# Re-pacing the input-projection phase: load order, filter network timing, and the row-scale broadcast and attention norm moved across interleaved chains

A Trainium2 kernel in Tile, reviewed for correctness before it was run.

## The reference

~~~python
import math
import jax, jax.numpy as jnp
from jax import lax
import numpy as np
D_MODEL = 2048
BATCH = 1
SEQ = 256
DEPTH = 1
HYENA_WIDTH = 1024
CONV_WIDTH = 3
FILTER_EMB_DIM = 33
FILTER_HIDDEN = 64
DECAY_TARGET = 1e-2
FAST_DECAY_PCT = 0.3
SLOW_DECAY_PCT = 1.5
DECAY_SHIFT = 0.05
N_HEADS = 8
QK_NOPE_DIM = 128
QK_ROPE_DIM = 64
V_HEAD_DIM = 128
Q_LORA_RANK = 512
KV_LORA_RANK = 256
ROPE_THETA = 10000.0
Q_BLOCK = 128
ATTN_WIDTH = N_HEADS * V_HEAD_DIM
MIX_WIDTH = HYENA_WIDTH + ATTN_WIDTH
IN_PROJ_WIDTH = 3 * HYENA_WIDTH + Q_LORA_RANK + KV_LORA_RANK + QK_ROPE_DIM
D_FF = 5632
NORM_EPS = 1e-6
kernel_name = "hybrid_hyena_mla_convffn_sandwich"
def _rmsnorm(x, gain):
    xf = x.astype(jnp.float32)
    y = xf * lax.rsqrt(jnp.mean(xf * xf, axis=-1, keepdims=True) + NORM_EPS)
    return (y * gain.astype(jnp.float32)).astype(x.dtype)
def _dwconv_centred(x, w, b):
    k = w.shape[0]
    half = k // 2
    s = x.shape[1]
    xp = jnp.pad(x, ((0, 0), (half, half), (0, 0)))
    return sum(xp[:, j:j + s] * w[j] for j in range(k)) + b
def _position_features(L):
    t = jnp.linspace(0.0, 1.0, L, dtype=jnp.float32)[:, None]
    bands = (FILTER_EMB_DIM - 1) // 2
    w = 2.0 * math.pi * jnp.arange(L, dtype=jnp.float32) / L
    f = jnp.linspace(1e-4, bands - 1, bands, dtype=jnp.float32)
    ang = w[:, None] * f[None, :]
    return t, jnp.concatenate([t, jnp.cos(ang), -jnp.sin(ang)], axis=-1)
def _implicit_filters(t, z, w1, b1, fr1, w2, b2, fr2, w3):
    f32 = jnp.float32
    L = t.shape[0]
    h = jnp.sin(fr1.astype(f32) * (z @ w1.astype(f32) + b1.astype(f32)))
    h = jnp.sin(fr2.astype(f32) * (h @ w2.astype(f32) + b2.astype(f32)))
    h = h @ w3.astype(f32)
    max_decay = math.log(DECAY_TARGET) / FAST_DECAY_PCT
    min_decay = math.log(DECAY_TARGET) / SLOW_DECAY_PCT
    deltas = jnp.abs(jnp.linspace(min_decay, max_decay, HYENA_WIDTH, dtype=f32))
    window = jnp.exp(-t * deltas[None, :]) + DECAY_SHIFT
    h = h.reshape(L, 2, HYENA_WIDTH) * window[:, None, :]
    h_fwd, h_bwd = h[:, 0], h[:, 1]
    return jnp.concatenate([h_fwd, jnp.zeros((1, HYENA_WIDTH), f32), h_bwd[1:][::-1]], axis=0)
def _bidir_long_conv(u, k2, bias):
    L = u.shape[1]
    n = 2 * L
    uf = jnp.fft.rfft(u.astype(jnp.float32), n=n, axis=1)
    kf = jnp.fft.rfft(k2, n=n, axis=0)
    y = jnp.fft.irfft(uf * kf[None], n=n, axis=1)[:, :L]
    return (y + u.astype(jnp.float32) * bias.astype(jnp.float32)).astype(u.dtype)
def _rope(x, cos, sin):
    x1, x2 = jnp.split(x, 2, axis=-1)
    return x * cos + jnp.concatenate([-x2, x1], axis=-1) * sin
def _mla(c_q, c_kv, k_pe, q_norm_gain, w_uq, kv_norm_gain, w_ukv, cos, sin):
    B, S, _ = c_q.shape
    dqk = QK_NOPE_DIM + QK_ROPE_DIM
    q = (_rmsnorm(c_q, q_norm_gain) @ w_uq).reshape(B, S, N_HEADS, dqk)
    q_nope, q_pe = q[..., :QK_NOPE_DIM], q[..., QK_NOPE_DIM:]
    kv = (_rmsnorm(c_kv, kv_norm_gain) @ w_ukv).reshape(B, S, N_HEADS, QK_NOPE_DIM + V_HEAD_DIM)
    k_nope, v = kv[..., :QK_NOPE_DIM], kv[..., QK_NOPE_DIM:]
    q_pe = _rope(q_pe, cos[:, None, :], sin[:, None, :])
    k_pe = _rope(k_pe, cos, sin)
    q = jnp.concatenate([q_nope, q_pe], axis=-1)
    k = jnp.concatenate([k_nope, jnp.broadcast_to(k_pe[:, :, None, :], (B, S, N_HEADS, QK_ROPE_DIM))], axis=-1)
    scale = dqk ** -0.5
    nb = S // Q_BLOCK
    qb = q.reshape(B, nb, Q_BLOCK, N_HEADS, dqk).transpose(1, 0, 2, 3, 4)
    def attend(q_blk):
        s = jnp.einsum('bqhd,bkhd->bhqk', q_blk, k).astype(jnp.float32) * scale
        p = jax.nn.softmax(s, axis=-1).astype(v.dtype)
        return jnp.einsum('bhqk,bkhd->bqhd', p, v)
    o = lax.map(attend, qb)
    return o.transpose(1, 0, 2, 3, 4).reshape(B, S, ATTN_WIDTH)
def setup_inputs(seed: int = 0) -> dict:
    key = jax.random.key(seed)
    ks = jax.random.split(key, 32)
    f32 = jnp.float32
    def nrm(k, shape, scale):
        return jax.random.normal(k, shape, f32) * scale
    def gain(k, n):
        return 1.0 + 0.05 * jax.random.normal(k, (DEPTH, n), f32)
    return {
        "x": nrm(ks[0], (BATCH, SEQ, D_MODEL), 1.0),
        "pre_mix_gain": gain(ks[1], D_MODEL),
        "w_in": nrm(ks[2], (DEPTH, D_MODEL, IN_PROJ_WIDTH), D_MODEL ** -0.5),
        "hyena_conv_w": nrm(ks[3], (DEPTH, CONV_WIDTH, 3 * HYENA_WIDTH), CONV_WIDTH ** -0.5),
        "hyena_conv_b": nrm(ks[4], (DEPTH, 3 * HYENA_WIDTH), 0.02),
        "filt_w1": nrm(ks[5], (DEPTH, FILTER_EMB_DIM, FILTER_HIDDEN), FILTER_EMB_DIM ** -0.5),
        "filt_b1": nrm(ks[6], (DEPTH, FILTER_HIDDEN), 0.02),
        "filt_freq1": 1.0 + 0.1 * jax.random.normal(ks[7], (DEPTH, FILTER_HIDDEN), f32),
        "filt_w2": nrm(ks[8], (DEPTH, FILTER_HIDDEN, FILTER_HIDDEN), FILTER_HIDDEN ** -0.5),
        "filt_b2": nrm(ks[9], (DEPTH, FILTER_HIDDEN), 0.02),
        "filt_freq2": 1.0 + 0.1 * jax.random.normal(ks[10], (DEPTH, FILTER_HIDDEN), f32),
        "filt_w3": nrm(ks[11], (DEPTH, FILTER_HIDDEN, 2 * HYENA_WIDTH), FILTER_HIDDEN ** -0.5),
        "hyena_bias": nrm(ks[12], (DEPTH, HYENA_WIDTH), 0.5),
        "q_norm_gain": gain(ks[13], Q_LORA_RANK),
        "w_uq": nrm(ks[14], (DEPTH, Q_LORA_RANK, N_HEADS * (QK_NOPE_DIM + QK_ROPE_DIM)), Q_LORA_RANK ** -0.5),
        "kv_norm_gain": gain(ks[15], KV_LORA_RANK),
        "w_ukv": nrm(ks[16], (DEPTH, KV_LORA_RANK, N_HEADS * (QK_NOPE_DIM + V_HEAD_DIM)), KV_LORA_RANK ** -0.5),
        "hyena_out_gain": gain(ks[17], HYENA_WIDTH),
        "attn_out_gain": gain(ks[18], ATTN_WIDTH),
        "w_out": nrm(ks[19], (DEPTH, MIX_WIDTH, D_MODEL), MIX_WIDTH ** -0.5),
        "post_mix_gain": gain(ks[20], D_MODEL),
        "pre_ffn_gain": gain(ks[21], D_MODEL),
        "w_up": nrm(ks[22], (DEPTH, D_MODEL, 2 * D_FF), D_MODEL ** -0.5),
        "ffn_conv_w": nrm(ks[23], (DEPTH, CONV_WIDTH, D_FF), CONV_WIDTH ** -0.5),
        "ffn_conv_b": nrm(ks[24], (DEPTH, D_FF), 0.02),
        "w_down": nrm(ks[25], (DEPTH, D_FF, D_MODEL), D_FF ** -0.5),
        "post_ffn_gain": gain(ks[26], D_MODEL),
    }
def reference(x, pre_mix_gain, w_in, hyena_conv_w, hyena_conv_b, filt_w1, filt_b1, filt_freq1,
              filt_w2, filt_b2, filt_freq2, filt_w3, hyena_bias, q_norm_gain, w_uq, kv_norm_gain,
              w_ukv, hyena_out_gain, attn_out_gain, w_out, post_mix_gain, pre_ffn_gain, w_up,
              ffn_conv_w, ffn_conv_b, w_down, post_ffn_gain):
    B, S, _ = x.shape
    pos = jnp.arange(S, dtype=jnp.float32)
    inv_freq = 1.0 / (ROPE_THETA ** (jnp.arange(0, QK_ROPE_DIM, 2, dtype=jnp.float32) / QK_ROPE_DIM))
    ang = pos[:, None] * inv_freq[None, :]
    ang = jnp.concatenate([ang, ang], axis=-1)
    cos = jnp.cos(ang).astype(x.dtype)
    sin = jnp.sin(ang).astype(x.dtype)
    t, z = _position_features(S)
    h = x
    for l in range(DEPTH):
        xn = _rmsnorm(h, pre_mix_gain[l])
        proj = xn @ w_in[l]
        o1 = 3 * HYENA_WIDTH
        o2 = o1 + Q_LORA_RANK
        o3 = o2 + KV_LORA_RANK
        xh, c_q, c_kv, k_pe = proj[..., :o1], proj[..., o1:o2], proj[..., o2:o3], proj[..., o3:]
        xh = _dwconv_centred(xh, hyena_conv_w[l], hyena_conv_b[l])
        x0 = xh[..., :HYENA_WIDTH]
        x1 = xh[..., HYENA_WIDTH:2 * HYENA_WIDTH]
        v = xh[..., 2 * HYENA_WIDTH:]
        k2 = _implicit_filters(t, z, filt_w1[l], filt_b1[l], filt_freq1[l], filt_w2[l], filt_b2[l],
                               filt_freq2[l], filt_w3[l])
        y_hyena = x0 * _bidir_long_conv(x1 * v, k2, hyena_bias[l])
        y_attn = _mla(c_q, c_kv, k_pe, q_norm_gain[l], w_uq[l], kv_norm_gain[l], w_ukv[l], cos, sin)
        mixed = jnp.concatenate([_rmsnorm(y_hyena, hyena_out_gain[l]),
                                 _rmsnorm(y_attn, attn_out_gain[l])], axis=-1) @ w_out[l]
        h = h + _rmsnorm(mixed, post_mix_gain[l])
        hn = _rmsnorm(h, pre_ffn_gain[l])
        gu = hn @ w_up[l]
        g = _dwconv_centred(gu[..., :D_FF], ffn_conv_w[l], ffn_conv_b[l])
        u = gu[..., D_FF:]
        f = (jax.nn.gelu(g, approximate=True) * u) @ w_down[l]
        h = h + _rmsnorm(f, post_ffn_gain[l])
    return h
_drawn_inputs = setup_inputs
def setup_inputs(seed=0):
    import zlib
    import numpy as np
    out = dict(_drawn_inputs(seed))
    spreads = {}
    factors = {'hyena_conv_b': 2.808, 'filt_b1': 3.223, 'ffn_conv_b': 5.011}
    for name, (base, spread) in spreads.items():
        noise = np.random.default_rng([zlib.crc32(name.encode()), seed]).standard_normal(out[name].shape)
        drawn = base * np.exp(spread * noise) if base else spread * noise
        out[name] = __import__('jax').numpy.asarray(drawn.astype(out[name].dtype))
    for name, factor in factors.items():
        out[name] = (out[name] * factor).astype(out[name].dtype)
    return out
~~~

## The kernel before

This version passed the check below.

Parts that the change does not touch are left out, as marked.

~~~python
import math
from contextlib import ExitStack
import numpy as np
import concourse.bacc as bacc
import concourse.bass as bass
import concourse.tile as tile
from concourse import mybir
from concourse.bass_utils import run_bass_kernel_spmd
from concourse.masks import make_identity
F32 = mybir.dt.float32
F32R = mybir.dt.float32r
AF = mybir.ActivationFunctionType
ALU = mybir.AluOpType
AX = mybir.AxisListType
P = 128
D = 2048
S = 256
KD = D // P
HW = 1024
NH = 8
RQ = 512
RKV = 256
ROPE = 64
DFF = 5632
NF = DFF // P
EPS = 1e-6
EMB = 33
FH = 64
SCALE = (128 + ROPE) ** -0.5
MAGIC = 12582912.0
# ... lines 31 to 33 left out
PI_LO = 3.1415925
V_PREMIX = 0
V_HCW = 16
V_HCB = 88
V_HBIAS = 112
V_QG = 120
V_KVG = 124
V_HG = 126
V_AG = 134
V_FCW = 142
V_FCB = 274
V_ALL = 318
def _body(ctx, tc, a):
# ... lines 47 to 49 left out
    const = ctx.enter_context(tc.tile_pool(name="const", bufs=1))
    wp = ctx.enter_context(tc.tile_pool(name="wp", bufs=4))
    psA = ctx.enter_context(tc.tile_pool(name="psA", bufs=2, space=bass.MemoryType.PSUM))
    psB = ctx.enter_context(tc.tile_pool(name="psB", bufs=3, space=bass.MemoryType.PSUM))
    psC = ctx.enter_context(tc.tile_pool(name="psC", bufs=3, space=bass.MemoryType.PSUM))
    def acc(name):
        return psA.tile([P, 512], F32, tag="acc", name=name)
    def mi(name):
        return psB.tile([P, 512], F32, tag="mi", name=name)
    def mj(name):
        return psC.tile([P, 512], F32, tag="mj", name=name)
    vec = const.tile([P, V_ALL], F32, name="vec")
    ident = const.tile([P, P], F32, name="ident")
    ones = const.tile([P, P], F32, name="ones")
    neghalf = const.tile([P, 1], F32, name="neghalf")
    def vc(i):
        return vec[:, i : i + 1]
    def split(dst, src):
        nc.scalar.copy(dst[0], src)
        nc.vector.tensor_sub(dst[1], src, dst[0].bitcast(F32))
    def split_scaled(hi, lo, src, g):
        ins = box["act"] = nc.scalar.activation(hi, src, AF.Copy, scale=g)
        box["dve"] = nc.vector.scalar_tensor_tensor(lo, src, g, hi.bitcast(F32), op0=ALU.mult, op1=ALU.subtract)
        return ins
    def mm3(ps, lh, ll, rh, rl, first, last):
        ins = nc.tensor.matmul(ps, lhsT=lh, rhs=rh, start=first, stop=False)
        nc.tensor.matmul(ps, lhsT=lh, rhs=rl, start=False, stop=False)
        nc.tensor.matmul(ps, lhsT=ll, rhs=rh, start=False, stop=last)
        return ins
    def wmm(ps, wh, wl, xt, first, last):
        nc.tensor.matmul(ps, lhsT=wh, rhs=xt, start=first, stop=False)
        nc.tensor.matmul(ps[:, :, 0, :], lhsT=wl, rhs=xt[:, :, 0, :], start=False, stop=last)
    def wm3(ps, wh, wl, xt, first, last):
        nc.tensor.matmul(ps, lhsT=wh, rhs=xt[:, :, 0, :], start=first, stop=False)
        nc.tensor.matmul(ps, lhsT=wh, rhs=xt[:, :, 1, :], start=False, stop=False)
        nc.tensor.matmul(ps, lhsT=wl, rhs=xt[:, :, 0, :], start=False, stop=last)
    def as4(ps):
        return ps.rearrange("p (b j t) -> p b j t", b=2, j=2)
    def join(dst, ps4, pool, tag, name, eng):
        d = dst.rearrange("p (b t) -> p b t", b=2)
        if eng is nc.vector:
            lo = pool.tile([P, 2, P], F32, tag=tag, name=name, bufs=2)
            nc.scalar.copy(lo, ps4[:, :, 1, :])
            nc.vector.tensor_add(d, ps4[:, :, 0, :], lo)
        else:
            both = pool.tile([P, 2, 2, P], F32, tag=tag, name=name, bufs=1)
            nc.scalar.copy(both, ps4)
            nc.gpsimd.tensor_tensor(d, both[:, :, 0, :], both[:, :, 1, :], op=ALU.add)
    def load(src, n, name):
        raw = wp.tile([P, 1024], F32, tag="raw", name=name)
        nc.sync.dma_start(raw[:, :n], src)
        return raw
    def split_w(raw, n, name, pool=None, cut=None):
        pool = pool or wp
        h = pool.tile([P, 1024], F32R, tag="wh", name=name + "h")
        l = pool.tile([P, 1024], F32R, tag="wl", name=name + "l")
        box["cast"] = nc.scalar.copy(h[:, :n], raw[:, :n])
        for e, o in ((nc.vector, slice(0, cut or n)), (nc.gpsimd, slice(cut or n, n))):
            if o.start < n:
                box["lo"] = e.tensor_tensor(l[:, o], raw[:, o], h[:, o].bitcast(F32), op=ALU.subtract)
        return h, l
    def stage(src, n, name, pool=None, cut=None):
        return split_w(load(src, n, name), n, name, pool, cut)
    def rms_scale(ss, n, name, pool, bufs=4):
        v = pool.tile([P, 1], F32, tag="rv", name=name + "v", bufs=bufs)
        nc.vector.tensor_scalar(v, ss, 1.0 / n, EPS, op0=ALU.mult, op1=ALU.add)
        r = pool.tile([P, 1], F32, tag="rr", name=name + "r", bufs=bufs)
        nc.gpsimd.tensor_tensor(r, v, neghalf, op=ALU.pow)
        return r
    def bcast_rows(ps, r, b, pool, nm):
        dg = pool.tile([P, P], F32, tag="dg", name=f"dg{nm}{b}", bufs=2)
        nc.vector.tensor_scalar(dg, ident, r, None, op0=ALU.mult)
        nc.tensor.matmul(ps[:, b * P : (b + 1) * P], lhsT=ones, rhs=dg, start=True, stop=True)
    chains = []
    box = {}
    def pause(n):
        for _ in range(n):
            yield
    def turn():
        for c in list(chains):
            if next(c, False) is False:
                chains.remove(c)
    make_identity(nc, ident)
    l_stack = es()
    yp = l_stack.enter_context(tc.tile_pool(name="yp", bufs=1, side="left"))
    spec = l_stack.enter_context(tc.tile_pool(name="spec", bufs=1, side="left"))
    xTp = l_stack.enter_context(tc.tile_pool(name="xTp", bufs=1, side="left"))
    xT = [xTp.tile([P, 2, 2, P], F32R, name=f"xT{k}") for k in range(KD)]
    ya = [yp.tile([P, S], F32, name=f"ya{i}") for i in range(8)]
    yh = [yp.tile([P, S], F32, name=f"yh{i}") for i in range(8)]
    sqa = yp.tile([P, S], F32, name="sqa")
    sqh = yp.tile([P, S], F32, name="sqh")
    rbx = yp.tile([P, S], F32, name="rbx")
    rope = yp.tile([P, 2, 2, ROPE], F32, name="rope")
    tabk = spec.tile([P, 2, 2, P], F32, name="tabk")
    tabf = [spec.tile([P, 2, 2, P], F32R, name=f"tabf{i}") for i in range(2)]
    tabi = spec.tile([P, 2, 2, P], F32, name="tabi")
    h2 = spec.tile([P, S], F32R, name="h2")
    pre_stack = es()
    pre = pre_stack.enter_context(tc.tile_pool(name="pre", bufs=1, side="right"))
    x = a["x"]
    zT = pre.tile([EMB, S], F32, name="zT")
    fv = pre.tile([P, 4], F32, name="fv")
    fw1 = pre.tile([EMB, P], F32, name="fw1")
    fw2 = pre.tile([FH, P], F32, name="fw2")
    nc.vector.memset(ones, 1.0)
    nc.vector.memset(neghalf, -0.5)
    sqx = pre.tile([P, S], F32, name="sqx")
    xraw = pre.tile([P, KD, 2, P], F32, name="xraw")
    def load_xT(k0, k1):
        nc.sync.dma_start(xraw[:, k0:k1].rearrange("p k b t -> p k (b t)"), a["xT"][:, k0:k1])
    def split_x(k):
# ... lines 162 to 164 left out
    pk = [acc("pk0"), mi("pk1")]
    rx = []
    def square_x(k):
        src = xraw[:, k].rearrange("p b t -> p (b t)")
        if k == 0:
            nc.scalar.activation(sqx, src, AF.Square)
        else:
            t = pre.tile([P, S], F32, tag="sqt", name=f"sqx{k}", bufs=2)
            with tc.issue_after(box["cast"].ins):
                nc.scalar.activation(t, src, AF.Square)
            nc.gpsimd.tensor_tensor(sqx, sqx, t, op=ALU.add)
    def row_scales():
        for k in range(KD):
            square_x(k)
            if k > 2:
                yield
        ps = mj("ssx")
        for b in range(2):
            nc.tensor.matmul(ps[:, b : b + 1], lhsT=sqx[:, b * P : (b + 1) * P], rhs=ones[:, 0:1],
                             start=True, stop=True)
        for b in range(2):
            rx.append(rms_scale(ps[:, b : b + 1], D, f"rx{b}", yp))
        yield
        prb = mj("prb")
        for b in range(2):
            bcast_rows(prb, rx[b], b, pre, "x")
        nc.scalar.copy(rbx, prb[:, :S])
    def sin_layer(ps, i, name, h):
        arg = pre.tile([P, S], F32, tag="sarg", name=name + "a")
        nc.vector.tensor_scalar(arg, ps, fv[:, 2 * i : 2 * i + 1], fv[:, 2 * i + 1 : 2 * i + 2],
                                op0=ALU.add, op1=ALU.mult)
        kk = pre.tile([P, S], F32, tag="skk", name=name + "k")
        nc.vector.tensor_scalar(kk, arg, 1.0 / (2 * math.pi), MAGIC, op0=ALU.mult, op1=ALU.add)
        nc.vector.tensor_scalar(kk, kk, -MAGIC, None, op0=ALU.add)
        for c in (C1, C2, C3):
            nc.vector.scalar_tensor_tensor(arg, kk, -c, arg, op0=ALU.mult, op1=ALU.add)
        nc.vector.tensor_scalar(arg, arg, PI_LO, -PI_LO, op0=ALU.min, op1=ALU.max)
        nc.scalar.activation(h, arg, AF.Sin)
    def filter_net():
        yield
        for t, nm in ((zT, "zT"), (fw1, "filt_w1"), (fv, "fvec"), (fw2, "filt_w2")):
            nc.sync.dma_start(t, a[nm])
        yield from pause(7)
        p1 = mj("f1")
        nc.tensor.matmul(p1[:, :S], lhsT=fw1, rhs=zT, start=True, stop=True)
        h1 = pre.tile([P, S], F32, name="h1")
        sin_layer(p1[:, :S], 0, "s1", h1)
        nc.sync.dma_start(rope, a["rope"])
        raw = pre.tile([P, 512], F32, name="tab_f")
        nc.sync.dma_start(raw, a["tab_f"])
        for t, nm in ((tabk, "tab_k"), (tabi, "tab_i")):
            nc.sync.dma_start(t.rearrange("p a b c -> p (a b c)"), a[nm])
        yield from pause(3)
        p2 = mj("f2")
        nc.tensor.matmul(p2[:, :S], lhsT=fw2, rhs=h1[:FH], start=True, stop=True)
        hf = pre.tile([P, S], F32, name="hf")
        sin_layer(p2[:, :S], 1, "s2", hf)
        hh = pre.tile([P, S], F32R, name="hh")
        nc.scalar.copy(hh, hf)
        nc.scalar.copy(h2[:FH], hf[:FH])
        nc.vector.tensor_sub(h2[FH:], hf[FH:], hh[FH:].bitcast(F32))
        yield
        split([t.rearrange("p a b c -> p (a b c)") for t in tabf], raw)
        yield
    raws = {}
    def load_wm(k):
        raws[k] = load(a["w_mla"][k], 832, f"wm{k}")
    load_xT(0, 1)
    nc.scalar.dma_start(vec, a["vec"])
    load_wm(0)
    warm = pre.tile([P, 1], F32, name="warm")
    nc.scalar.copy(warm, neghalf)
    for _ in range(11):
        nc.tensor.matmul(pk[1][:, :P], lhsT=ones, rhs=ones, start=True, stop=True)
    load_wm(1)
    load_xT(1, 4)
    load_wm(2)
    load_wm(3)
    load_xT(4, 8)
    split_x(0)
    chains.extend([row_scales(), filter_net()])
    wm = {}
    for k in range(KD):
        if k >= 4:
            load_wm(k)
        with tc.issue_after(evac[k].ins):
            wm[k] = split_w(raws[k], 832, f"wm{k}")
        if k + 1 < KD:
            with tc.issue_after(box["cast"].ins), tc.issue_after(box["lo"].ins):
                split_x(k + 1)
        wh, wl = wm[k]
        for b in range(2):
            for ps, c0, c1 in ((pq[b], 0, 512), (pk[b], 512, 832)):
                box["mla"] = mm3(ps[:, : c1 - c0], xT[k][:, b, 0, :], xT[k][:, b, 1, :],
                                 wh[:, c0:c1], wl[:, c0:c1], k == 0, k == KD - 1)
        if k in (1, 4):
            load_xT(8 + 4 * (k // 4), 12 + 4 * (k // 4))
        turn()
    assert not chains
    pre_stack.close()
    hy = l_stack.enter_context(tc.tile_pool(name="hy", bufs=1, side="left"))
    at_stack = es()
    at = at_stack.enter_context(tc.tile_pool(name="at", bufs=1, side="right"))
    cT = [at.tile([P, 2, 2, P], F32R, name=f"cT{k}") for k in range(6)]
    kpr = [[at.tile([P, S], F32R, name=f"kpr{h}{j}") for j in range(2)] for h in range(2)]
    def rotate(dst, src, b, n, pool):
        cosv = rope[:, b, 0, :].unsqueeze(1).to_broadcast((P, n, ROPE))
        sin1 = rope[:, b, 1, 0:32].unsqueeze(1).to_broadcast((P, n, 32))
        sin2 = rope[:, b, 1, 32:64].unsqueeze(1).to_broadcast((P, n, 32))
        t = pool.tile([P, n, ROPE], F32, tag="rot", name="rot", bufs=2)
        nc.vector.tensor_tensor(dst, src, cosv, op=ALU.mult)
        nc.vector.tensor_tensor(t[:, :, 0:32], src[:, :, 32:64], sin1, op=ALU.mult)
        nc.vector.tensor_tensor(t[:, :, 32:64], src[:, :, 0:32], sin2, op=ALU.mult)
        nc.vector.tensor_add(dst, dst, t)
    def latents():
        lat = []
        for b in range(2):
            tq = at.tile([P, 512], F32, tag="p", name=f"latq{b}", bufs=2)
            tk = at.tile([P, 320], F32, tag="qs", name=f"latk{b}", bufs=2)
            nc.scalar.activation(tq, pq[b], AF.Copy, scale=rx[b])
            nc.scalar.activation(tk, pk[b][:, 0:320], AF.Copy, scale=rx[b])
            lat.append((tq, tk))
        rr = []
        krs = []
        for b in range(2):
            tq, tk = lat[b]
            ss = [at.tile([P, 1], F32, tag="lss", name=f"lss{b}{i}", bufs=4) for i in range(2)]
            j = at.tile([P, 512], F32, tag="qT0", name=f"lj{b}")
            nc.scalar.activation(j, tq, AF.Square, accum_out=ss[0])
            j = at.tile([P, 512], F32, tag="kT0", name=f"lj2{b}")
            nc.scalar.activation(j[:, 0:256], tk[:, 0:256], AF.Square, accum_out=ss[1])
            rr.append((rms_scale(ss[0], RQ, f"rq{b}", at), rms_scale(ss[1], RKV, f"rk{b}", at)))
        for b in range(2):
            tq, tk = lat[b]
            nc.vector.tensor_scalar(tq, tq, rr[b][0], None, op0=ALU.mult)
            nc.vector.tensor_scalar(tk[:, 0:256], tk[:, 0:256], rr[b][1], None, op0=ALU.mult)
            kr = at.tile([P, 2, 2 * ROPE], F32, tag="kr", name=f"kr{b}", bufs=2)
            nc.gpsimd.memset(kr, 0.0)
            rotate(kr[:, 0:1, 0:ROPE], tk[:, 256:320].unsqueeze(1), b, 1, at)
            nc.vector.tensor_copy(kr[:, 1, ROPE:], kr[:, 0, 0:ROPE])
            krs.append(kr)
        yield from pause(2)
        def turn_c(ps, ks):
            for b in range(2):
                tq, tk = lat[b]
                for j, k in enumerate(ks):
                    nc.tensor.transpose(ps[j // 2][:, (j % 2) * S + b * P : (j % 2) * S + (b + 1) * P],
                                        (tq if k < 4 else tk)[:, k % 4 * P : (k % 4 + 1) * P], ident)
            for j, k in enumerate(ks):
                src = ps[j // 2][:, (j % 2) * S : (j % 2 + 1) * S].rearrange("p (b t) -> p b t", b=2)
                split_scaled(cT[k][:, :, 0, :], cT[k][:, :, 1, :], src, vc(V_QG + k))
        turn_c([mi("cps0"), mi("cps1")], range(4))
        yield from pause(2)
        turn_c([mi("cps2")], (4, 5))
        kpT = mi("kpT")
        for b in range(2):
            for h in range(2):
                nc.tensor.transpose(kpT[:, h * S + b * P : h * S + (b + 1) * P], krs[b][:, h, :], ident)
        for h in range(2):
            split(kpr[h], kpT[:, h * S : (h + 1) * S])
        yield
    def attn_q(g):
        wh, wl = stage(a["w_uqn"][g], 1024, f"wuq{g}")
        qT = [at.tile([P, 512], F32R, tag=f"qT{j}", name=f"qT{g}{j}") for j in range(2)]
# ... lines 329 to 335 left out
    def attn_rope(gg):
# ... lines 337 to 344 left out
        for b in range(2):
            qs = at.tile([P, S], F32, tag="qrs", name=f"qrs{gg}{b}", bufs=2)
# ... lines 347 to 350 left out
    def attn_kv(g):
        wkv = stage(a["w_ukv"][g], 1024, f"wkv{g}")
        kT = [at.tile([P, 512], F32R, tag=f"kT{j}", name=f"kT{g}{j}") for j in range(2)]
        v = at.tile([P, 512], F32, tag="v", name=f"v{g}", bufs=2)
# ... lines 355 to 362 left out
        for b in range(2):
            for k in range(2):
                o = k * 512 + 256
                mm3(vps[:, b * S : (b + 1) * S], cT[4 + k][:, b, 0, :], cT[4 + k][:, b, 1, :],
                    wkv[0][:, o : o + 256], wkv[1][:, o : o + 256], k == 0, k == 1)
        nc.scalar.copy(v, vps)
        return kT, v
    def attn_turn(g, qss):
        qr = [at.tile([P, S], F32R, tag=f"qr{j}", name=f"qr{g}{j}") for j in range(2)]
        rT = mi(f"qrT{g}")
        for b in range(2):
            nc.tensor.transpose(rT[:, b * P : (b + 1) * P], qss[b][:, (g % 2) * P : (g % 2 + 1) * P], ident)
        split(qr, rT[:, 0:S])
        return qr
    def attn_scores(g, h, qT, qr, kT):
        sc = mi(f"sc{g}{h}")
        for b in range(2):
            o = sc[:, b * S : (b + 1) * S]
            c = h * S + b * P
            mm3(o, qT[0][:, c : c + P], qT[1][:, c : c + P],
                kT[0][:, h * S : (h + 1) * S], kT[1][:, h * S : (h + 1) * S], True, False)
            mm3(o, qr[0][:, b * P : (b + 1) * P], qr[1][:, b * P : (b + 1) * P],
                kpr[h][0], kpr[h][1], False, True)
        mx = at.tile([P, 2], F32, tag="mx", name=f"mx{g}{h}", bufs=2)
        nc.vector.reduce_max(mx, sc.rearrange("p (b k) -> p b k", b=2), axis=AX.X)
        nc.vector.tensor_scalar(mx, mx, -SCALE, None, op0=ALU.mult)
        p = at.tile([P, 2, S], F32, tag="p", name=f"p{g}{h}", bufs=2)
        sm = at.tile([P, 2], F32, tag="sm", name=f"sm{g}{h}", bufs=2)
# ... lines 391 to 397 left out
    def attn_pT(g, h, p):
# ... lines 399 to 403 left out
        ph = at.tile([P, 512], F32, tag=f"ph{h}", name=f"ph{g}{h}", bufs=2)
# ... lines 405 to 444 left out
    def square_sum(dst, y, i, nm):
        if i == 0:
            nc.scalar.activation(dst, y, AF.Square)
        else:
            t = yp.tile([P, S], F32, tag="sqt", name=f"sq{nm}{i}", bufs=2)
            nc.scalar.activation(t, y, AF.Square)
            nc.gpsimd.tensor_tensor(dst, dst, t, op=ALU.add)
    def conv3(dst, src, wv, bv):
        nc.scalar.activation(dst, src, AF.Identity, bias=vc(bv), scale=vc(wv + 1))
        nc.vector.scalar_tensor_tensor(dst[:, 1:], src[:, : S - 1], vc(wv), dst[:, 1:],
                                       op0=ALU.mult, op1=ALU.add)
        nc.vector.scalar_tensor_tensor(dst[:, : S - 1], src[:, 1:], vc(wv + 2), dst[:, : S - 1],
                                       op0=ALU.mult, op1=ALU.add)
    cv = {}
    def filt_load(i):
        w3 = hy.tile([P, 512], F32, tag="w3", name=f"w3{i}")
        for half in range(2):
            nc.sync.dma_start(w3[half * FH : (half + 1) * FH], a["w3"][i])
        wins = []
        for par in range(2):
            win = hy.tile([P, 512], F32, tag=f"win{par}", name=f"win{i}{par}")
# ... lines 466 to 468 left out
    def filt_w(i, w3):
        w3h, w3l = [hy.tile([P, 512], F32R, tag=f"uT{j}", name=f"w3{i}{j}") for j in range(2)]
        nc.scalar.copy(w3h, w3)
        nc.vector.tensor_sub(w3l, w3, w3h.bitcast(F32))
        return w3h, w3l
    def filt_time(i, w3h, w3l, wins):
        hls = []
        for par in range(2):
            ph = mj(f"h3{i}{par}")
            hp = h2[:, par * P : (par + 1) * P]
            nc.tensor.matmul(ph, lhsT=hp, rhs=w3h, start=True, stop=False)
            nc.tensor.matmul(ph, lhsT=hp, rhs=w3l, start=False, stop=True)
            hw = hy.tile([P, 2, S], F32, tag=f"p{1 + par}", name=f"hw{i}{par}")
            nc.vector.tensor_mul(hw.rearrange("p d c -> p (d c)"), ph, wins[par])
            sd = hy.tile([P, 2, S], F32, tag=f"PM{par}", name=f"sd{i}{par}")
# ... lines 484 to 487 left out
    def filt_freq(i, hls):
        eo = []
        for par in range(2):
            ps = mj(f"K{i}{par}")
            for cs in range(2):
                nc.tensor.matmul(ps[:, cs * S : (cs + 1) * S], lhsT=tabk[:, par, cs, :],
                                 rhs=hls[par][:, cs, :], start=True, stop=True)
            eo.append(ps)
        o = hy.tile([P, 512], F32, tag="p1", name=f"Ko{i}")
        nc.scalar.mul(o, eo[1], 1.0 / S)
        K = [hy.tile([P, 2, S], F32, tag=f"K{ft}", name=f"K{i}{ft}") for ft in range(2)]
        for ft, op in ((0, ALU.add), (1, ALU.subtract)):
            nc.vector.scalar_tensor_tensor(K[ft].rearrange("p c n -> p (c n)"), eo[0], 1.0 / S, o,
                                           op0=ALU.mult, op1=op)
        return K
    def hyena_tail(i, gi, c, ps):
        z = hy.tile([P, S], F32, tag="z", name=f"z{i}{gi}{c}", bufs=2)
        nc.vector.tensor_mul(z, ps, rbx)
        t = hy.tile([P, S], F32, tag=f"cv{gi}{c}", name=f"cv{i}{gi}{c}", bufs=2 if gi == 1 else 1)
        ch = (1, 2, 0)[gi] * 8 + 2 * i + c
        conv3(t, z, V_HCW + 3 * ch, V_HCB + ch)
        cv[i, gi, c] = t
        if gi == 1:
            nc.vector.tensor_tensor(t, t, cv[i, 0, c], op=ALU.mult)
    def conv_turn(i):
        uT = [hy.tile([P, 2, S], F32R, tag=f"uT{j}", name=f"uT{i}{j}") for j in range(2)]
        pt = mj(f"uTp{i}")
        for par in range(2):
            for c in range(2):
                nc.tensor.transpose(pt[:, par * S + c * P : par * S + (c + 1) * P],
                                    cv[i, 1, c].rearrange("p (t e) -> p e t", e=2)[:, par, :], ident)
        split([t.rearrange("p a b -> p (a b)") for t in uT], pt)
        return uT
    def conv_freq(i, uT, K):
        eo = []
        for par in range(2):
            ps = mj(f"AB{i}{par}")
            for cs in range(2):
                mm3(ps[:, cs * S : (cs + 1) * S], tabf[0][:, par, cs, :], tabf[1][:, par, cs, :],
                    uT[0][:, par, :], uT[1][:, par, :], True, True)
            eo.append(ps)
        o = hy.tile([P, 512], F32, tag="p1", name=f"ABo{i}")
        nc.scalar.copy(o, eo[1])
        PM = [hy.tile([P, 2, S], F32, tag=f"PM{ft}", name=f"PM{i}{ft}") for ft in range(2)]
        for ft, op in ((0, ALU.add), (1, ALU.subtract)):
            nc.vector.tensor_tensor(PM[ft].rearrange("p c n -> p (c n)"), eo[0], o, op=op)
        for ft in range(2):
            p1 = hy.tile([P, 2, S], F32, tag="p1", name=f"p1{i}{ft}")
            p2 = hy.tile([P, 2, S], F32, tag="p2", name=f"p2{i}{ft}")
            nc.vector.tensor_tensor(p1, PM[ft], K[ft][:, 0:1, :].to_broadcast((P, 2, S)), op=ALU.mult)
            nc.vector.tensor_tensor(p2, PM[ft], K[ft][:, 1:2, :].to_broadcast((P, 2, S)), op=ALU.mult)
            nc.vector.tensor_tensor(PM[ft][:, 0, :], p1[:, 0, :], p2[:, 1, :], op=ALU.subtract)
            nc.vector.tensor_tensor(PM[ft][:, 1, :], p1[:, 1, :], p2[:, 0, :], op=ALU.add)
        return PM
    def conv_halves(i, PM):
        Y = []
        for par, op in ((0, ALU.add), (1, ALU.subtract)):
            w = hy.tile([P, 2, S], F32, tag=f"Y{par}", name=f"W{i}{par}")
# ... lines 546 to 548 left out
    def conv_back(i, Y):
        ps = mj(f"yc{i}")
        for par in range(2):
            for cs in range(2):
                nc.tensor.matmul(ps[:, par * S : (par + 1) * S], lhsT=tabi[:, par, cs, :],
                                 rhs=Y[par][:, cs, :], start=cs == 0, stop=cs == 1)
        yc = hy.tile([P, 2, S], F32, tag="w3", name=f"ycs{i}")
        nc.scalar.copy(yc.rearrange("p e c -> p (e c)"), ps)
        return yc
    def conv_gate(i, yc):
        pt = mj(f"ycT{i}")
        for c in range(2):
            for par in range(2):
                nc.tensor.transpose(pt[:, c * S + par * P : c * S + (par + 1) * P],
                                    yc[:, par, c * P : (c + 1) * P], ident)
        for c in range(2):
# ... lines 565 to 567 left out
            nc.vector.scalar_tensor_tensor(uv, uv, vc(V_HBIAS + n),
                                           pt[:, c * S : (c + 1) * S].rearrange("p (e t) -> p e t", e=2),
                                           op0=ALU.mult, op1=ALU.add)
            nc.vector.tensor_tensor(yh[n], u, cv[i, 2, c], op=ALU.mult)
            square_sum(sqh, yh[n], n, "h")
    gated = []
    def gate_chain(i, yc):
        yield
        while (i, 2, 1) not in cv:
            yield
        conv_gate(i, yc)
        gated.append(i)
    def hyena_chain():
        w3, wins = filt_load(0)
        yield
        w3s = filt_w(0, w3)
        yield from pause(2)
        hls = filt_time(0, *w3s, wins)
        yield from pause(2)
        K = filt_freq(0, hls)
        uT = None
        for i in range(4):
            yield
            if uT is None:
                while (i, 1, 1) not in cv:
                    yield
                yield from pause(2)
                uT = conv_turn(i)
            yield from pause(2)
            PM = conv_freq(i, uT, K)
            uT = None
# ... lines 599 to 601 left out
            Y = conv_halves(i, PM)
            if i < 3:
                w3s = filt_w(i + 1, w3)
            yield from pause(3)
            chains.append(gate_chain(i, conv_back(i, Y)))
            if i < 3:
                yield
                hls = filt_time(i + 1, *w3s, wins)
                yield from pause(3)
                K = filt_freq(i + 1, hls)
                if (i + 1, 1, 1) in cv:
                    uT = conv_turn(i + 1)
        while len(gated) < 4:
            yield
        yield from pause(2)
        yield from channel_norm(sqh, yh, V_HG, mix[8:16], "h", mj)
    def channel_norm(sq, ys, gv, mix, nm, ps):
        rb = ps(f"rb{nm}")
        ps = ps(f"css{nm}")
        for b in range(2):
            nc.tensor.matmul(ps[:, b : b + 1], lhsT=sq[:, b * P : (b + 1) * P], rhs=ones[:, 0:1],
                             start=True, stop=True)
        r = [rms_scale(ps[:, b : b + 1], 1024, f"rn{nm}{b}", mixp) for b in range(2)]
        yield
        if nm == 'a':
            yield
        for b in range(2):
            bcast_rows(rb, r[b], b, mixp, "n" + nm)
        for i in range(8):
            nc.vector.scalar_tensor_tensor(ys[i], ys[i], vc(gv + i), rb[:, 0:S], op0=ALU.mult, op1=ALU.mult)
            split((mix[i][:, 0, :], mix[i][:, 1, :]), ys[i])
    mix_stack = es()
    def attention_chain():
        nonlocal mixp, mix
        yield from latents()
        yield from attention()
        yield from pause(2)
        at_stack.close()
        mixp = mix_stack.enter_context(tc.tile_pool(name="mixp", bufs=1, side="right"))
        mix = [mixp.tile([P, 2, S], F32R, name=f"mix{k}") for k in range(KD)]
        yield from channel_norm(sqa, ya, V_AG, mix[0:8], "a", mi)
    mixp = mix = None
    att = attention_chain()
    chains += [att, hyena_chain()]
    next(att)
    order = [(0, 0), (0, 1), (1, 0), (0, 2), (1, 1), (2, 0),
             (2, 1), (1, 2), (3, 0), (3, 1), (2, 2), (3, 2)]
    for i, gi in order:
        for c in range(2):
            ps = acc(f"hi{i}{gi}{c}")[:, :S]
            for kh in range(2):
                wh, wl = stage(a["w_hy"][i, gi, c, kh], 1024, f"why{i}{gi}{c}{kh}")
                for kk in range(8):
                    k = kh * 8 + kk
                    wm3(ps, wh[:, kk * P : (kk + 1) * P], wl[:, kk * P : (kk + 1) * P], xT[k],
                        k == 0, k == KD - 1)
                if kh == 1:
                    hyena_tail(i, gi, c, ps)
                turn()
    assert att not in chains
    def row_units(wname, nk, half, lT, ps, hold, held):
        for k in range(nk):
            w = stage(a[wname][half, k], 1024, f"{wname}{half}{k}")
            for b in range(2):
                if b == 1 and k >= nk - hold:
                    held.append((k, w))
                    continue
# ... lines 669 to 674 left out
    def row_finish(ps, half, b, c, gain, tmp, ssq, pool):
        o = half * 1024 + c * 512
        n = half * 2 + c
        j = pool.tile([P, 512], F32, tag="junk", name=f"j{half}{b}{c}", bufs=1)
        nc.scalar.activation(j, ps[b][c], AF.Square, accum_out=ssq[b][:, n : n + 1])
        r = None
        with es() as after:
            if n == 3:
                v = pool.tile([P, 1], F32, tag="rv", name=f"rw{b}v", bufs=4)
                ins = nc.vector.tensor_scalar(v, ssq[b][:, 3:4], 1.0 / D, box.pop(f"part{b}"),
                                              op0=ALU.mult, op1=ALU.add)
                r = pool.tile([P, 1], F32, tag="rr", name=f"rw{b}r", bufs=4)
                nc.gpsimd.tensor_tensor(r, v, neghalf, op=ALU.pow)
                after.enter_context(tc.issue_after(ins.ins))
            nc.vector.tensor_mul(tmp[b][:, o : o + 512], ps[b][c], gain[:, o : o + 512])
        if n == 2:
            part = pool.tile([P, 1], F32, tag="rp", name=f"rp{b}", bufs=2)
            nc.vector.reduce_sum(part, ssq[b][:, 0:3], axis=AX.X)
            nc.vector.tensor_scalar(part, part, 1.0 / D, EPS, op0=ALU.mult, op1=ALU.add)
            box[f"part{b}"] = part
        return r
    def row_banks(half, nm):
        new = ((mj, mj), (mj, mi)) if half else ((acc, acc), (mi, mi))
        return [[new[b][c](f"{nm}{b}{c}") for c in range(2)] for b in range(2)]
    def row_r(ssq, n, nm, pool):
        ss = pool.tile([P, 1], F32, tag="rss", name=nm + "ss", bufs=2)
        nc.vector.reduce_sum(ss, ssq, axis=AX.X)
        return rms_scale(ss, n, nm, pool)
    psw = row_banks(0, "wo0")
    units = row_units("w_out", KD, 0, mix, psw, 0, None)
    for _ in range(8):
        next(units)
        turn()
    while chains:
        turn()
    l_stack.close()
    hp = ctx.enter_context(tc.tile_pool(name="hp", bufs=1, side="left"))
    h = [hp.tile([P, D], F32, name=f"h{b}") for b in range(2)]
    rb2 = hp.tile([P, S], F32, name="rb2")
    hn_stack = es()
    hnp = hn_stack.enter_context(tc.tile_pool(name="hnp", bufs=1, side="left"))
    hnTq = [hnp.tile([P, 4, 2, 2, P], F32R, name=f"hnT{c}") for c in range(4)]
    hnT = [hnTq[k // 4][:, k % 4] for k in range(KD)]
    pm_stack = es()
    pm = pm_stack.enter_context(tc.tile_pool(name="pm", bufs=1, side="left"))
    up0 = pm_stack.enter_context(tc.tile_pool(name="up0", bufs=4, side="left"))
    gbm = pm.tile([P, D], F32, name="gbm")
    nc.gpsimd.dma_start(gbm, a["post_mix_gain"].partition_broadcast(P))
    gbn = pm.tile([P, D], F32, name="gbn")
# ... lines 724 to 726 left out
    tmp = [pm.tile([P, D], F32, name=f"tmp{b}") for b in range(2)]
    ssq = [pm.tile([P, 4], F32, name=f"ssq{b}") for b in range(2)]
    ss2 = [pm.tile([P, 4], F32, name=f"ss2{b}") for b in range(2)]
# ... lines 730 to 734 left out
    def post_mix(b, r1):
        for c in range(4):
            o = slice(c * 512, (c + 1) * 512)
            nc.vector.scalar_tensor_tensor(h[b][:, o], tmp[b][:, o], r1, h[b][:, o],
                                           op0=ALU.mult, op1=ALU.add)
            hg = tmp[b][:, o]
            nc.gpsimd.tensor_tensor(hg, h[b][:, o], gbn[:, o], op=ALU.mult)
            pt = (mj if c % 2 and b == 0 else mi)(f"hT{b}{c}")
            for i in range(4):
                nc.tensor.transpose(pt[:, i * P : (i + 1) * P], hg[:, i * P : (i + 1) * P], ident)
            pt = pt.rearrange("p (k t) -> p k t", k=4)
            hi, lo = hnTq[c][:, :, b, 0, :], hnTq[c][:, :, b, 1, :]
            box[b, c, 0] = box["act"] = nc.scalar.copy(hi, pt)
            box[b, c, 1] = nc.vector.tensor_sub(lo, pt, hi.bitcast(F32))
            yield
    def squares2(b):
        for c in range(4):
            j = pm.tile([P, 512], F32, tag="junk", name=f"j2{b}{c}", bufs=1)
            with tc.issue_after(box["act"].ins):
                nc.scalar.activation(j, h[b][:, c * 512 : (c + 1) * 512], AF.Square,
                                     accum_out=ss2[b][:, c : c + 1])
    HOLD = 4
# ... lines 757 to 764 left out
    for i, (c, (k, w)) in enumerate((c, kw) for c in range(2) for kw in held):
        row_emit(psw[1][c], mix, k, 1, w, c, KD)
        if i == HOLD - 1:
            row_finish(psw, 1, 1, 0, gbm, tmp, ssq, pm)
        if i % 2 and i > 4:
            next(chain, None)
    r1 = row_finish(psw, 1, 1, 1, gbm, tmp, ssq, pm)
    mix_stack.close()
    fpa_stack = es()
    fq = fpa_stack.enter_context(tc.tile_pool(name="fq", bufs=2, side="right"))
    fpa = fpa_stack.enter_context(tc.tile_pool(name="fpa", bufs=1, side="right"))
    NFA = 12
    fT = [fpa.tile([P, 2, S], F32R, name=f"fT{k}") for k in range(NFA)]
    def up_tail(n, pg, pu):
        g = fq.tile([P, S], F32, tag="g", name=f"g{n}")
        u = fq.tile([P, S], F32, tag="u", name=f"u{n}")
        join(g, pg, fq, "jl", f"jg{n}", nc.vector)
        nc.gpsimd.tensor_tensor(g, g, rb2, op=ALU.mult)
        join(u, pu, fq, "jl", f"ju{n}", nc.vector)
        nc.gpsimd.tensor_tensor(u, u, rb2, op=ALU.mult)
        t = fq.tile([P, S], F32, tag="t", name=f"t{n}")
# ... lines 786 to 819 left out
    for n in range(1, NF):
        if n == 4:
            fpb = fpa_stack.enter_context(tc.tile_pool(name="fpb", bufs=1, side="right"))
            fT += [fpb.tile([P, 2, S], F32R, name=f"fT{k}") for k in range(NFA, NF)]
# ... lines 824 to 839 left out
    fin = ctx.enter_context(tc.tile_pool(name="fin", bufs=1, side="left"))
    gbf = fin.tile([P, D], F32, name="gbf")
    nc.gpsimd.dma_start(gbf, a["post_ffn_gain"].partition_broadcast(P))
    tmpf = [fin.tile([P, D], F32, name=f"tmpf{b}") for b in range(2)]
    ssf = [fin.tile([P, 4], F32, name=f"ssf{b}") for b in range(2)]
# ... lines 845 to 867 left out
def _tables():
    f32 = np.float32
    L = S
# ... lines 871 to 944 left out
def kernel(**inputs):
# ... lines 946 to 949 left out
    for k, v in arrays.items():
        feed["in_" + k] = v
        a[k] = nc.dram_tensor("in_" + k, v.shape, mybir.dt.from_np(v.dtype), kind="ExternalInput").ap()
    a["out"] = nc.dram_tensor("out_y", (S, D), F32, kind="ExternalOutput").ap()
# ... lines 954 to 958 left out
~~~

## The change

The change smooths the start of the kernel. It loads the pre-mix gains first, brings the transposed input in smaller and later pieces, and holds the filter network's matmuls and first vector ops behind the current weight step, so that they do not delay the main projection. The broadcast of the row scales into `rbx` moves from the projection phase to the first turn of the Hyena phase, just before its first reader. The attention channel norm now yields every two tiles, so that its vector and scalar work interleaves with the Hyena projections.

~~~diff
--- before.py
+++ after.py
@@ -183,41 +183,40 @@
             nc.tensor.matmul(ps[:, b : b + 1], lhsT=sqx[:, b * P : (b + 1) * P], rhs=ones[:, 0:1],
                              start=True, stop=True)
         for b in range(2):
             rx.append(rms_scale(ps[:, b : b + 1], D, f"rx{b}", yp))
-        yield
-        prb = mj("prb")
-        for b in range(2):
-            bcast_rows(prb, rx[b], b, pre, "x")
-        nc.scalar.copy(rbx, prb[:, :S])
     def sin_layer(ps, i, name, h):
         arg = pre.tile([P, S], F32, tag="sarg", name=name + "a")
-        nc.vector.tensor_scalar(arg, ps, fv[:, 2 * i : 2 * i + 1], fv[:, 2 * i + 1 : 2 * i + 2],
-                                op0=ALU.add, op1=ALU.mult)
+        with tc.issue_after(box["lo"].ins):
+            nc.vector.tensor_scalar(arg, ps, fv[:, 2 * i : 2 * i + 1], fv[:, 2 * i + 1 : 2 * i + 2],
+                                    op0=ALU.add, op1=ALU.mult)
         kk = pre.tile([P, S], F32, tag="skk", name=name + "k")
         nc.vector.tensor_scalar(kk, arg, 1.0 / (2 * math.pi), MAGIC, op0=ALU.mult, op1=ALU.add)
         nc.vector.tensor_scalar(kk, kk, -MAGIC, None, op0=ALU.add)
         for c in (C1, C2, C3):
             nc.vector.scalar_tensor_tensor(arg, kk, -c, arg, op0=ALU.mult, op1=ALU.add)
         nc.vector.tensor_scalar(arg, arg, PI_LO, -PI_LO, op0=ALU.min, op1=ALU.max)
         nc.scalar.activation(h, arg, AF.Sin)
     def filter_net():
-        yield
+        yield from pause(2)
         for t, nm in ((zT, "zT"), (fw1, "filt_w1"), (fv, "fvec"), (fw2, "filt_w2")):
             nc.sync.dma_start(t, a[nm])
-        yield from pause(7)
+        yield from pause(3)
         p1 = mj("f1")
-        nc.tensor.matmul(p1[:, :S], lhsT=fw1, rhs=zT, start=True, stop=True)
+        with tc.issue_after(box["mla"].ins):
+            nc.tensor.matmul(p1[:, :S], lhsT=fw1, rhs=zT, start=True, stop=True)
         h1 = pre.tile([P, S], F32, name="h1")
         sin_layer(p1[:, :S], 0, "s1", h1)
+        yield from pause(3)
         nc.sync.dma_start(rope, a["rope"])
         raw = pre.tile([P, 512], F32, name="tab_f")
         nc.sync.dma_start(raw, a["tab_f"])
+        yield
         for t, nm in ((tabk, "tab_k"), (tabi, "tab_i")):
             nc.sync.dma_start(t.rearrange("p a b c -> p (a b c)"), a[nm])
-        yield from pause(3)
         p2 = mj("f2")
-        nc.tensor.matmul(p2[:, :S], lhsT=fw2, rhs=h1[:FH], start=True, stop=True)
+        with tc.issue_after(box["mla"].ins):
+            nc.tensor.matmul(p2[:, :S], lhsT=fw2, rhs=h1[:FH], start=True, stop=True)
         hf = pre.tile([P, S], F32, name="hf")
         sin_layer(p2[:, :S], 1, "s2", hf)
         hh = pre.tile([P, S], F32R, name="hh")
         nc.scalar.copy(hh, hf)
@@ -229,19 +228,20 @@
     raws = {}
     def load_wm(k):
         raws[k] = load(a["w_mla"][k], 832, f"wm{k}")
     load_xT(0, 1)
-    nc.scalar.dma_start(vec, a["vec"])
+    nc.scalar.dma_start(vec[:, :V_HCW], a["vec"][:, :V_HCW])
     load_wm(0)
+    nc.scalar.dma_start(vec[:, V_HCW:], a["vec"][:, V_HCW:])
     warm = pre.tile([P, 1], F32, name="warm")
     nc.scalar.copy(warm, neghalf)
     for _ in range(11):
         nc.tensor.matmul(pk[1][:, :P], lhsT=ones, rhs=ones, start=True, stop=True)
+    load_xT(1, 2)
     load_wm(1)
-    load_xT(1, 4)
+    load_xT(2, 4)
     load_wm(2)
     load_wm(3)
-    load_xT(4, 8)
     split_x(0)
     chains.extend([row_scales(), filter_net()])
     wm = {}
     for k in range(KD):
@@ -256,10 +256,10 @@
         for b in range(2):
             for ps, c0, c1 in ((pq[b], 0, 512), (pk[b], 512, 832)):
                 box["mla"] = mm3(ps[:, : c1 - c0], xT[k][:, b, 0, :], xT[k][:, b, 1, :],
                                  wh[:, c0:c1], wl[:, c0:c1], k == 0, k == KD - 1)
-        if k in (1, 4):
-            load_xT(8 + 4 * (k // 4), 12 + 4 * (k // 4))
+        if k in (0, 3, 6):
+            load_xT(4 + 4 * (k // 3), 8 + 4 * (k // 3))
         turn()
     assert not chains
     pre_stack.close()
     hy = l_stack.enter_context(tc.tile_pool(name="hy", bufs=1, side="left"))
@@ -576,8 +576,14 @@
         while (i, 2, 1) not in cv:
             yield
         conv_gate(i, yc)
         gated.append(i)
+    def row_scale_tile():
+        prb = mj("prb")
+        for b in range(2):
+            bcast_rows(prb, rx[b], b, hy, "x")
+        nc.scalar.copy(rbx, prb[:, :S])
+        yield
     def hyena_chain():
         w3, wins = filt_load(0)
         yield
         w3s = filt_w(0, w3)
@@ -629,8 +635,10 @@
             bcast_rows(rb, r[b], b, mixp, "n" + nm)
         for i in range(8):
             nc.vector.scalar_tensor_tensor(ys[i], ys[i], vc(gv + i), rb[:, 0:S], op0=ALU.mult, op1=ALU.mult)
             split((mix[i][:, 0, :], mix[i][:, 1, :]), ys[i])
+            if nm == "a" and i in (1, 3, 5):
+                yield
     mix_stack = es()
     def attention_chain():
         nonlocal mixp, mix
         yield from latents()
@@ -641,9 +649,9 @@
         mix = [mixp.tile([P, 2, S], F32R, name=f"mix{k}") for k in range(KD)]
         yield from channel_norm(sqa, ya, V_AG, mix[0:8], "a", mi)
     mixp = mix = None
     att = attention_chain()
-    chains += [att, hyena_chain()]
+    chains += [att, row_scale_tile(), hyena_chain()]
     next(att)
     order = [(0, 0), (0, 1), (1, 0), (0, 2), (1, 1), (2, 0),
              (2, 1), (1, 2), (3, 0), (3, 1), (2, 2), (3, 2)]
     for i, gi in order:
~~~

## The check

The check is the build for the chip, then a run in the instruction-level simulator with its race detector on. The run must end, and the outputs must be finite and agree with the reference within bounds. The ways it can end:

A. it passes
B. a data race: two accesses to the same memory (SBUF, PSUM or DRAM) that nothing orders, a PSUM bank conflict among them
C. a semaphore race: a wait that different increments can meet, or an increment or clear that is not ordered with a wait and can change what the wait sees
D. deadlock or hang: instructions wait on each other for ever, whether the build finds the cycle, the simulator stops, or the run times out
E. NaN or inf turns up in an output or on the way
F. wrong values: finite, but they differ from the reference by more than the check allows
G. a read of memory that was never written or still holds another tile's data, or an access out of bounds
H. the build refuses the kernel: no space, an operand or instruction that the hardware rules do not allow, or a check of the builder such as low-precision accumulation
I. the chip stops the program with an error

## The review, before the run

**Chain lengths in the first phase.** The loop makes 16 turns and then runs `assert not chains`.
- `row_scales` yields for k = 3..15, which is 13 yields. It reaches the `ssx` matmuls on turn 14 and ends there.
- `filter_net` now runs its small loads on turn 3, `p1` on turn 6, and the rope and `tab_f` loads on turn 9. The `tabk`/`tabi` loads and `p2` come on turn 10, the `tabf` split on turn 11, and it ends on turn 12. Both chains fit.

**Trace order of `xraw` loads against reads.** A read traced before its load would see unwritten memory.
- Tiles 0..3 are loaded before the loop. `if k in (0, 3, 6)` gives 4..7 at k=0, 8..11 at k=3 and 12..15 at k=6, each ahead of `turn()`.
- `square_x` reads 0..3 on turn 1, and after that tile k+3 in trip k. Tile 4 is read at k=1, tile 8 at k=5, tile 12 at k=9.
- `split_x(k + 1)` reads tile 4 at k=3, tile 8 at k=7 and tile 12 at k=11. All are loaded earlier.

**`vec` in two DMAs.** Columns 0..15 and 16..317 are disjoint and cover the tile. The gains for the input split lie in the first part; every later `vc` reader is traced after both. Safe.

**`rbx`.** The writer is now `row_scale_tile`; the visible reader is `nc.vector.tensor_mul(z, ps, rbx)` in `hyena_tail`. `turn()` runs after kh=0 of the first output, so `nc.scalar.copy(rbx, prb[:, :S])` is traced before the first tail at kh=1. `rx` holds two of four `rr` slots in `yp`, which stays open, and no other visible tile takes that tag there.

**PSUM.** `prb` takes an `mj` slot after `f1`, `f2` and `ssx`, and before `h300`. Each of these is evacuated by work that does not depend on `prb`. The open `hi000` group is in an `acc` bank, so `start=True` on `prb` cannot clear its bits (the Trainium skill, "PSUM — Partial Sum Buffer": the clear covers only the written bank and quadrants).

**Ordering edges.** `box["lo"]` is a Vector instruction here because `cut` is None. `box["mla"]` is the first matmul of the last group in the current trip. Both exist before the first `turn()`, and neither depends on the filter network, so no cycle arises. The SP queue also gains no cycle: the moved loads write fresh space, and for its slot `load_wm(k)` waits only on `split_w(k-4)`.

**SBUF space.** `dg` moves from `pre` to `hy`, adding 1 KiB during the fullest phase. The visible tiles come to roughly:
- const 2.3, `wp` 48, `yp` 22.3, `spec` 9 and `xTp` 32 KiB
- `hy` 37 with `dg`
- `at` about 51

That is about 202 of the roughly 208 usable KiB (the Trainium skill, "SBUF — State Buffer"). It leaves about 6 KiB for tags in omitted lines. This is tight, but the omitted lines seem to hold mostly small or reused tags.

**Attention chain length.** This is the place that deserves the least trust. `channel_norm` for "a" gains three yields, and `assert att not in chains` follows 48 turns.
- After `next(att)`, `latents` finishes so that `attention()` starts on turn 5.
- With N yields inside `attention()`, the chain formerly ended on turn 9+N and now ends on turn 12+N. This needs N ≤ 36, where N ≤ 39 sufficed before.
- `attention()` is not shown. Four head groups at eight or nine yields give 32 to 36, which fits, though perhaps only just.

A miss would be an assertion at build time, not a wrong result.

**Norm split across turns.** `rb` keeps its `mi` bank a few turns longer. Only attention uses `mi` in that window, and `row_banks` comes after the assert. The Hyena norm reads `mix` only after all four gates, later than the attention chain's assignment.

**Numerics.** No arithmetic changed, only placement.

Chances: A 0.82, B 0.02, C 0.01, D 0.04, E 0.01, F 0.01, G 0.02, H 0.06, I 0.01.

Forecast: A

## The result

The version passed the check.

## An earlier try

An earlier version of this change read memory that it had not written, or went out of bounds:

~~~text
RuntimeError: Attempt to read data for sbuf tensor rbx_121 (id: 44) accessed memory that's uninitialized
~~~

From that version to this one:

~~~diff
--- before.py
+++ after.py
@@ -572,23 +572,23 @@
             square_sum(sqh, yh[n], n, "h")
     gated = []
     def gate_chain(i, yc):
         yield
         while (i, 2, 1) not in cv:
             yield
         conv_gate(i, yc)
         gated.append(i)
     def row_scale_tile():
-        yield
         prb = mj("prb")
         for b in range(2):
             bcast_rows(prb, rx[b], b, hy, "x")
         nc.scalar.copy(rbx, prb[:, :S])
+        yield
     def hyena_chain():
         w3, wins = filt_load(0)
         yield
         w3s = filt_w(0, w3)
         yield from pause(2)
         hls = filt_time(0, *w3s, wins)
         yield from pause(2)
         K = filt_freq(0, hls)
         uT = None
~~~

## Which parts matter

Each of these was run through the same check:

- the change without its part at lines 187 to 195 (from `yield`) of the kernel before: passed the check
- the change without its part at lines 204 to 219 (from `yield`) of the kernel before: passed the check
- the change without its part at lines 233 to 235 (from `nc.scalar.dma_start(vec, a["vec"])`) of the kernel before: passed the check

## Why

**The row-scale tile `rbx`.** This is where the code has no slack, and the earlier try decides it. `chains += [att, row_scale_tile(), hyena_chain()]` is followed by `next(att)`, which advances the attention chain alone.

The first output is `(0, 0)` with c=0. At kh=0 no tail is traced, and `turn()` runs turn 1. At kh=1, `hyena_tail(i, gi, c, ps)` is traced before turn 2, and it reads the tile in `nc.vector.tensor_mul(z, ps, rbx)`.

In this version turn 1 traces `nc.scalar.copy(rbx, prb[:, :S])`. The write therefore stands before the first read in code order, and Tile orders the two as a plain read after write.

In the earlier try the `yield` stood first in `row_scale_tile`. Turn 1 then traced none of its body, the first tail read the tile, and only turn 2 traced the write. The simulator stopped with "Attempt to read data for sbuf tensor rbx_121 (id: 44) accessed memory that's uninitialized". Moving that one line to the end is the whole repair.

The trailing `yield` also keeps the function a generator. Without any `yield` the call would run while the list is built and return `None`, which `next` cannot advance (not run).

**Turns in the first phase.** The loop gives 16 turns before `assert not chains`. `row_scales` makes 13 yields, traces the `ssx` matmuls on turn 14 and ends there. `filter_net` ends on turn 12.

With the part at lines 204 to 219 left out, the old pauses put `p1` on turn 9 and `p2` on turn 12, and the chain ends on turn 14. That passed, so the new pacing and its two `box["mla"]` edges are not needed to pass the check.

With the part at lines 187 to 195 left out, the old broadcast stays in `row_scales` and the `box["lo"]` edge in `sin_layer` is gone. `row_scales` then ends on turn 15. That passed too. In that run `rbx` is written in both places, so it does not test the new writer by itself.

**Later `xraw` loads.** `if k in (0, 3, 6):` stands before `turn()`. Tile 4 is loaded in trip 0 and squared in trip 1. Tile 8 is loaded in trip 3 and squared in trip 5. Tile 12 is loaded in trip 6 and squared in trip 9. `split_x(k + 1)` asks for each of them later still. Loading tile 4 first in trip 2 would put its square before its load (not run).

**`vec` in two transfers.** The slices `[:, :V_HCW]` and `[:, V_HCW:]` are disjoint and cover the tile, and both are traced ahead of the loop. With that part left out (lines 233 to 235) the single transfer passed as well.

**The attention norm.** Three more yields move the end of the attention chain from turn 9+N to turn 12+N, where N is the number of yields in `attention()`. The projection loop has 12 · 2 · 2 = 48 turns, and `assert att not in chains` held, so N is at most 36.

`mix` is assigned on turn 7+N, so by turn 43. The Hyena norm needs all four gates, and the last gate needs `cv[3, 2, 1]`, which is written just before turn 48. `mix` is therefore never `None` there.

**Space.** The two `dg` slots now in `hy` add 1 KiB per partition. The build accepted it.

**Not settled.** The runs do not show how many turns or bytes are spare. The moved `xT` loads and the new norm yields were not left out one at a time. Nothing shows whether the change saves time.

## On a chip

The pass shows ordering and values in the simulator; whether the new pacing saves any time on a chip rests on nothing shown. The Trainium skill's "ScalarE: Activation LUTs" describes activations as piecewise cubics from loaded tables with a per-function error, and no run shown tells whether the simulator matches those bits for `Sin` and the other functions used.

## The review in hindsight

The forecast of A was right. The deciding step was the `rbx` bullet: "`turn()` runs after kh=0 of the first output, so `nc.scalar.copy(rbx, prb[:, :S])` is traced before the first tail at kh=1." The earlier try confirms exactly this count, since one turn later the same read met an unwritten tile.

One thing was left unsaid. The review gave the least trust to the length of the attention chain, whose margin depends on `attention()`, which is left out of the printed kernel. It listed `rbx` as closed without saying that it has no spare turn: a `yield` one line higher in `row_scale_tile` breaks it. That margin could be counted from the printed code alone.

The counts of 12+N turns, of N ≤ 36 and of the first-phase turns agree with the pass. The space estimate of about 202 KiB is neither confirmed nor refuted in detail; the pass shows only that the kernel fits.

## What to carry to other kernels

When a write moves into a generator that is advanced by turns, count the turn on which it is traced and the turn before which its first reader is traced. A `yield` before the write instead of after it can turn a good kernel into a read of unwritten memory, as the `rbx` error shows. When pauses or yields are added, recount every chain against the assertion that it has ended. Pacing edges and pauses that only delay work may be unnecessary for correctness, as two of the runs with a part left out show, so start the review at moved writers, and still check each added edge for a cycle.
